# A change to a kernel

A Trainium2 kernel in raw Bass. Each change is traced through the code before it is run; then its result is given, and at the end why.

## The inputs

From the reference program:

~~~python
D_MODEL = 1024
BATCH = 1
SEQ = 512
DEPTH = 1
D_MIX = D_MODEL
D_RWKV = D_MIX // 2
D_S5 = D_MIX - D_RWKV
RWKV_HEAD = 64
N_RWKV_HEADS = D_RWKV // RWKV_HEAD
LORA_W = 64
LORA_A = 64
LORA_G = 128
S5_CH = 16
N_S5_GROUPS = D_S5 // S5_CH
S5_STATE = 64
D_FF = ((8 * D_MODEL // 3 + 255) // 256) * 256
D_SHIFT = 3 * D_RWKV + LORA_W + LORA_A + LORA_G
D_IN = D_SHIFT + D_S5
NORM_EPS = 1e-6
LNX_EPS = 64e-5
DT_MIN = 1e-3
DT_MAX = 1e-1
DEPTH_2 = 2
GROUP_WIDTH = D_MODEL // 2
D_MIX_2 = 3 * GROUP_WIDTH
BLOCK = 128
RMS_EPS = 1e-6
NEG_INF = -1e30
MLA_HEADS = 8
MLA_NOPE_DIM = 64
MLA_ROPE_DIM = 32
MLA_QK_DIM = MLA_NOPE_DIM + MLA_ROPE_DIM
MLA_V_DIM = 64
MLA_Q_LORA = 256
MLA_KV_LORA = 128
ROPE_THETA = 10000.0
CONV_DIM = GROUP_WIDTH
CONV_WIDTH = 3
SWA_HEADS = 8
SWA_KV_HEADS = 2
SWA_GROUP = SWA_HEADS // SWA_KV_HEADS
SWA_HEAD_DIM = 64
SWA_WINDOW = 128
IN_COLS = sum(IN_SPLITS)
_drawn_inputs = setup_inputs
def setup_inputs(seed=0):
    out = dict(first_inputs(seed))
    for name, value in second_inputs(seed + 1).items():
        if name != "x":
            out[name + "_2"] = value
    return out
def setup_inputs(seed=0):
    import zlib
    import numpy as np
    out = dict(_drawn_inputs(seed))
    spreads = {}
    factors = {'b_ada': 2.753,
     'rw_a0': 4.243,
     'rw_lnx_w': 3.896,
     'rw_lnx_b': 8.0,
     's5_a_re': 8.0,
     's5_b_glu': 8.0,
     'norm_g_2': 2.782,
     'mla_q_a_norm_2': 8.0,
     'mla_kv_a_norm_2': 8.0,
     'mla_q_norm_2': 8.0,
     'mla_k_norm_2': 8.0,
     'swa_q_norm_2': 8.0,
     'swa_k_norm_2': 8.0,
     'swa_sinks_2': 4.698}
    for name, (base, spread) in spreads.items():
        noise = np.random.default_rng([zlib.crc32(name.encode()), seed]).standard_normal(out[name].shape)
        drawn = base * np.exp(spread * noise) if base else spread * noise
        out[name] = __import__('jax').numpy.asarray(drawn.astype(out[name].dtype))
    for name, factor in factors.items():
        out[name] = (out[name] * factor).astype(out[name].dtype)
    return out
~~~

## The kernel

This version passes the check below. Parts that the changes do not touch are left out, as marked.

~~~python
import math
import numpy as np
import concourse.bass as bass
from concourse import mybir
from contextlib import ExitStack
F32 = mybir.dt.float32
F32R = mybir.dt.float32r
ALU = mybir.AluOpType
ACT = mybir.ActivationFunctionType
AX = mybir.AxisListType
T = 512
NT = 8
# ... lines 13 to 28 left out
PCOLS = {}
# ... lines 30 to 42 left out
CC = {}
# ... lines 44 to 91 left out
    def inc(self, *events):
        self.n += self.step
        for event in events:
            self.at[event] = self.n
        return self.sem, self.step
SOFAR = "all that was signalled so far"
class Count:
    def then_inc(self, *a, **kw):
        return self
    wait_ge = matmul = transpose = activation = tensor_tensor = tensor_scalar = then_inc
    scalar_tensor_tensor = tensor_copy = tensor_reduce = tensor_tensor_scan = then_inc
    reciprocal = memset = dma_start = then_inc
class Plan:
    def __init__(self, nc, d, out):
        self.nc, self.d, self.out = nc, d, out
        self.signals, self.bank, self.order, self.tiles = {}, {}, [], {}
        self.whole = set()
    def s(self, name, step=1):
        if name not in self.signals:
            self.signals[name] = Signal(name, step)
        return self.signals[name]
# ... lines 113 to 125 left out
        self.X = put("X", NT * T).reshape([128, NT, T])
# ... lines 127 to 132 left out
        self.nst = put("nst", 612)
# ... lines 134 to 141 left out
    def kc(self, i):
        s, _ = CC["k"]
        return self.cst[:, s + i:s + i + 1]
    def pc(self, name, i=0, n=1):
        s, _ = PCOLS[name]
        return self.par[:, s + i:s + i + n]
# ... lines 148 to 171 left out
    def views(self):
        R = self.region
        self.cact32 = self.nst[:, 8:264].rearrange("p (r c) -> p r c", c=32)
        self.one_sc = self.nst[:, 536:544]
        self.homes = [*(R(4 * i, 1024) for i in range(7)), R(88, 1024), *(R(52 + 4 * i, 1024) for i in range(7)),
                      self.H[:, 6:8, :].rearrange("p a t -> p (a t)")]
# ... lines 178 to 183 stand in the diff
        self.s5p = R(38, 4, 256)
# ... lines 185 to 193 left out
        low, high = self.X[:, 0:4, :], self.X[:, 4:8, :]
# ... lines 195 to 210 left out
        self.M, self.LT, self.KA, self.KR, self.MT = (R(x, 4, 512) for x in (52, 60, 68, 76, 84))
# ... lines 212 to 222 left out
        self.ntmp = {"h1": R(28, 3, 512), "h2": R(120, 3, 512), "f": R(120, 3, 512), "g": R(126, 3, 512),
                     "l1": R(67, 3, 512)}
        self.lw, self.c2 = R(109.5, 2560), R(24, NC2)
        self.RT = R(33, 4, 4, 2, 16)
        self.G, self.L, self.LST = R(0, 12, 512), R(37, 3, 512), R(35.5, 352)
        self.LSQ, self.KRf, self.KRt = R(75, 3, 512), R(81, 512)[0:32], R(35, 4, 32)
# ... lines 229 to 235 left out
        self.SV, self.WT_ = R(105.5, 4, 128), R(95.5, 4, 640)
        self.WSQ = [R(119.5, 640), R(122, 640)]
        self.SQT = [R(x, 512) for x in (37, 39, 41, 33, 107.5)]
        self.YC, self.CU, self.CH = R(119.5, 4, 512), R(127.5, 516), R(129.75, 512)
# ... lines 240 to 252 left out
    def wait_ge(self, s, event):
        value = s.n if event is SOFAR else s.at[event] if s.sem is not None else s.at.get(event, 1)
        if self.passed.get(s.name, 0) < value:
            self.passed[s.name] = value
            self.e.wait_ge(s.sem, value)
    def ahead(self):
        u = self.block // 8
        for x in (u, u + 1):
            if x not in self.begun and x not in self.k.whole and x < UNITS:
                self.begun.add(x)
                self.unit(x)
    def blocks(self, n):
        for _ in range(n):
            if self.block % 8 == 0:
                self.ahead()
            self.block += 1
            if self.block % 8 == 0 and self.block // 8 - 1 in self.k.whole:
                self.whole_done(self.block // 8 - 1)
    def units(self, n):
        for _ in range(n):
# ... lines 273 to 289 left out
        for _ in range(n):
# ... lines 291 to 295 left out
    def dense_tiles(self, n, parts, rows=8, also=()):
        also = iter(also)
        self.ahead()
        next(parts)
        next(parts)
        for r in range(rows):
            if r < rows - 2:
                next(parts)
            self.blocks(n)
            next(also, None)
# ... lines 306 to 309 left out
class Tensor(Engine):
# ... lines 311 to 314 left out
        self.D = k.s("dense")
# ... lines 316 to 326 left out
        bank, emptied = self.free.pop(0)
        for s, event in emptied:
            self.wait_ge(s, event)
        self.k.bank[use] = bank
        return bank
    def give(self, use, *emptied):
        self.free.append((self.k.bank[use], emptied))
# ... lines 334 to 357 left out
    def dense_rows(self, tiles, ready, M=None, rows=range(8)):
        k = self.k
        for r in rows:
            for j, (name, n) in enumerate(tiles):
                ps = k.bank[name, n] if r else self.take((name, n))
                w = self.weights((name, n, r))
                for s, event in ready[r]:
                    self.wait_ge(s, event)
                m = M[j] if M else 128
                ins = self.mms(ps[0:m, :], [x[:, 0:m] for x in w], k.Hs[r], r == 0, r == 7)
                self.used(ins, *([(name, n)] if r == 7 else []))
# ... lines 369 to 375 stand in the diff
        self.ada_sum(0)
        self.dense_rows(tiles, ready, rows=range(3))
        self.ada_units(1, range(8))
        self.dense_rows(tiles, ready, rows=range(3, 4))
        self.ada_sum(1)
        self.dense_rows(tiles, ready, rows=range(4, 8))
# ... lines 382 to 385 left out
        self.play(MIX, r=self.rwkv(), s=s5, a=self.ada_columns(), g=self.group_norm(), o=self.begin_outs())
# ... lines 387 to 401 stand in the diff
        self.wait_ge(k.s("cst", 16), 0)
        for r in range(8):
            self.wait_ge(k.s("norm_sq"), ("h1", r))
            self.mm(ps[:, :], k.C("ones"), k.ntmp["h1"][:, r % 3, :], r == 0, r == 7).then_inc(*k.s("norm_pe").inc(("h1", "sq", r)))
        self.give(("h1", "sums"), (k.s("norm_act"), ("h1", "ln")))
# ... lines 407 to 427 left out
        ps = self.take(("ada", g))
# ... lines 429 to 443 left out
    def token_sums(self, name):
        k = self.k
        ps = self.take((name, "sums"))
        self.wait_ge(k.s("norm_acc"), (name, 7))
        for q in range(4):
            ins = self.mm(ps[:, q:q + 1], k.ntmp[name][:, 2, q * 128:q * 128 + 128], k.C("ones")[:, 0:1], q == 0, True)
        ins.then_inc(*k.s("norm_pe").inc((name, "sums")))
    def spread(self, name):
        k = self.k
        ps = self.take((name, "spread"))
        self.wait_ge(k.s("norm_dve"), (name, "diag"))
        for q in range(4):
            ins = self.mm(ps[:, q * 128:q * 128 + 128], k.C("ones"), k.diag[:, q, :], q == 0, True)
        ins.then_inc(*k.s("norm_pe").inc((name, "spread")))
    def norm(self, name):
        v = self.k.s("norm_dve")
        self.token_sums(name)
# ... lines 461 to 476 stand in the diff
        self.wait_ge(k.s("tab"), "end")
# ... lines 478 to 525 left out
        for _ in range(1 + 7 + 7 + 2):
# ... lines 527 to 556 left out
        ps = self.take("s5norm")
# ... lines 558 to 797 left out
        ps = self.take((name, n))
# ... lines 799 to 825 left out
    def out_one(self):
# ... lines 827 to 829 left out
        for r in range(4):
            for n in range(4):
                w = self.weights(("out", n, r))
                for s, event in each[r]:
                    self.wait_ge(s, event)
# ... lines 835 to 841 left out
# ... lines 842 to 848 stand in the diff
                    ps = self.take((name, n))
                    self.dense((name, n), [(name, n, r) for r in range(8)], k.Hs, ps[:, :])
# ... lines 851 to 856 left out
    def layer(self, l):
# ... lines 858 to 867 left out
        for n in range(8):
# ... lines 869 to 873 left out
            self.give((o, n), (k.s("x3"), (l, n)))
# ... lines 875 to 884 stand in the diff
        ps = self.take((l, "lsum"))
# ... lines 886 to 892 left out
        self.give((l, "lsum"), (dve, (l, "mean")))
        ps = self.take((l, "ropet"))
        self.wait_ge(act, (l, "rope"))
# ... lines 896 to 902 stand in the diff
# ... lines 903 to 987 left out
    def proj(self, l, n, *emptied):
        k = self.k
        ps = self.take((self.name, n))
        self.dense((self.name, n), [(self.name, n, r) for r in range(8)], k.Hs, ps[:, :])
        self.give((self.name, n), *emptied)
    def dense_rest(self, l):
        k = self.k
# ... lines 995 to 1001 stand in the diff
# ... lines 1002 to 1004 left out
            self.used(ins, *([(l, "wq")] if r == 7 else []))
# ... lines 1006 to 1019 left out
        def gate():
# ... lines 1021 to 1023 left out
        for _ in range(2):
            gate()
            yield
        gate()
        yield
        self.window_t(l)
# ... lines 1030 to 1042 stand in the diff
        for n in range(4):
# ... lines 1044 to 1108 left out
class Vector(Engine):
    def tt(self, out, a, b, op):
        return self.e.tensor_tensor(out=out, in0=a, in1=b, op=op)
    def ts(self, out, a, s1, op0, s2=None, op1=None):
        if s2 is None:
            return self.e.tensor_scalar(out=out, in0=a, scalar1=s1, scalar2=None, op0=op0)
        return self.e.tensor_scalar(out=out, in0=a, scalar1=s1, scalar2=s2, op0=op0, op1=op1)
    def stt(self, out, a, s, b, op0, op1):
        return self.e.scalar_tensor_tensor(out=out, in0=a, scalar=s, in1=b, op0=op0, op1=op1)
    def cp(self, out, a):
        return self.e.tensor_copy(out, a)
    def low(self, out, src, hi):
        return self.tt(out, src, hi.bitcast(F32), ALU.subtract)
    def unit(self, u):
        k = self.k
        hi, lo = k.wpair(u)
# ... lines 1125 to 1128 left out
    def program(self):
        k = self.k
        D = k.s("dense")
        self.wait_ge(k.s("in0", 16), "par")
        tables = self.s5_tables()
        for _ in range(14):
# ... lines 1135 to 1158 left out
        self.ts(k.one_sc, k.ada[:, 32:40], 1.0, ALU.add).then_inc(*k.s("norm_sc").inc(1))
        self.add_square("h2", 7)
        self.dense_tiles(4, self.norm_apply("h2", [k.one_sc[:, r:r + 1] for r in range(8)],
                                            [k.ada[:, 24 + r:25 + r] for r in range(8)]))
        self.ffn()
        for l in range(2):
            self.layer(l)
            x3 = k.s("x3")
# ... lines 1167 to 1176 stand in the diff
        tmp, acc = k.ntmp[name], k.s("norm_acc")
        if r == 0:
            return
        self.wait_ge(k.s("norm_sq"), (name, r))
        if r > 1:
            self.wait_ge(acc, (name, r - 1))
        self.tt(tmp[:, 2, :], tmp[:, 2, :], tmp[:, r % 2, :], ALU.add).then_inc(*acc.inc((name, r)))
    def first_parts(self):
        k = self.k
        act, dve = k.s("norm_act"), k.s("norm_dve")
        root = k.ntmp["h1"][:, 2, :]
        for r in range(8):
# ... lines 1189 to 1197 left out
            self.wait_ge(act, ("h1", "hi", r))
            self.wait_ge(dve, ("h1", "x", r))
            self.stt(lo, x, k.ada[:, r:r + 1], hi.bitcast(F32), ALU.add, ALU.subtract).then_inc(*dve.inc(("h1", "lo", r)))
            yield
    def diag(self, name, before, r):
        k = self.k
        if before:
            self.wait_ge(k.s("norm_pe"), (before, "spread"))
# ... lines 1206 to 1270 stand in the diff
        self.wait_ge(k.s("cols_pe"), g)
        self.tt(k.ada[:, o:o + 4], ps[:, 0:4], k.pc("b_ada", o, 4), ALU.add).then_inc(*a.inc(("shift", g)))
        self.stt(k.one_sc[:, o:o + 4], ps[:, 4:8], 1.0, k.pc("b_ada", 8 + o, 4), ALU.add, ALU.add).then_inc(*a.inc(g))
# ... lines 1274 to 1289 left out
    def s5_tables(self):
        k = self.k
        tab, act = k.s("tab"), k.s("tab_act")
        dt, xr, mag, xi, kf, r, sn, cs, den, pr_, cr, ci, t1, t2, t3, t4, cc = k.sm[:17]
# ... lines 1294 to 1304 left out
        M = 12582912.0
# ... lines 1306 to 1352 left out
        for lo, n in ((1, 1), (2, 2), (4, 4)):
# ... lines 1354 to 1366 left out
        for lo, n in ((1, 1), (2, 2), (4, 4)):
# ... lines 1368 to 1390 left out
        for dst, n, p0, p1, a, b, op in (
                (VT[:, :, 0], 8, PR, PI, BB[:, 0], BB[:, 1], ALU.subtract),
                (VT[:, :, 1], 8, PR, PI, BB[:, 1], BB[:, 0], ALU.add),
                (W[:, 0], 9, PR, PI, cre, cim, ALU.subtract),
                (W[:, 1], 9, k.NPI, PR, cre, cim, ALU.subtract)):
# ... lines 1396 to 1444 left out
        for _ in range(4):
# ... lines 1446 to 1484 left out
        for _ in range(4 + 1):
# ... lines 1486 to 1589 left out
        before = k.s("gram_pool")
# ... lines 1591 to 1660 left out
    def ffn(self):
        k = self.k
        D, act, dve, pool = k.s("dense"), k.s("ffn_act"), k.s("ffn_dve"), k.s("ffn_pool")
        for n in range(DFF_T):
            if n >= 2:
                self.blocks(16)
            self.wait_ge(D, ("up", n))
            self.wait_ge(act, ("gate", n))
            if n >= 2:
                self.wait_ge(act, ("hi", n - 2))
# ... lines 1671 to 1685 stand in the diff
# ... lines 1686 to 1697 left out
    def gated(self, l, ms):
        k = self.k
        for m in ms:
# ... lines 1701 to 1703 left out
            else:
                self.wait_ge(k.s("rest_dve"), (l, "yc", m - 4))
            src = k.SO[:, m - 8, :] if m >= 8 else k.YC[:, m - 4, :]
            self.tt(k.G[:, m, :], k.G[:, m, :], src, ALU.mult).then_inc(*k.s("gate_dve").inc((l, "y", m)))
            self.out_split(l, m)
    def latents(self, l):
# ... lines 1710 to 1720 stand in the diff
        k = self.k
        pe, act, dve, pool = k.s("qk_pe"), k.s("qk_act"), k.s("qk_dve"), k.s("qk_pool")
        ST = k.LST
        h96 = lambda ps: ps[:, 0:384].rearrange("p (h d) -> p h d", h=4)
        h64 = lambda ps: ps[:, :].rearrange("p (h d) -> p h d", d=64)
        bc = lambda ap, n: ap.unsqueeze(2).broadcast_to((128, ap.shape[1], n))
# ... lines 1727 to 1740 left out
            self.e.tensor_reduce(out=s_, in_=sq, op=ALU.add, axis=AX.X).then_inc(*dve.inc((l, "sums", q)))
# ... lines 1742 to 1808 left out
# ... lines 1809 to 1817 stand in the diff
            if r % 2:
                yield
# ... lines 1820 to 1835 stand in the diff
        gate(2)
        yield
        gate(3)
        yield
        CU, YC = k.CU, k.YC
# ... lines 1841 to 1853 stand in the diff
            self.stt(y, CU[:, 2:514], k.pc(f"cw{l}", 8 + j), y, ALU.mult, ALU.add).then_inc(*dve.inc((l, "tap2", j)))
            yield
# ... lines 1856 to 1864 stand in the diff
# ... lines 1865 to 1933 left out
class Scalar(Engine):
    def af(self, out, a, f, bias=None, scale=1.0, acc=None):
        kw = {} if bias is None else {"bias": bias}
        if acc is not None:
            kw["accum_out"] = acc
        return self.e.activation(out, a, f, scale=scale, **kw)
    def cp(self, out, a):
        return self.e.activation(out, a, ACT.Copy)
    def unit(self, u):
        k = self.k
        hi, _ = k.wpair(u)
# ... lines 1945 to 1951 left out
    def program(self):
# ... lines 1953 to 1956 left out
        for _ in self.s5_tables():
# ... lines 1958 to 1979 left out
        self.dense_tiles(4, self.norm_apply("h2", [k.ada[:, 24 + r:25 + r] for r in range(8)]))
        self.ffn()
        for l in range(2):
# ... lines 1983 to 1985 left out
            for n in range(8):
# ... lines 1987 to 1994 stand in the diff
    def square(self, name, r, src, *when, gain=None):
        k = self.k
        tmp = k.ntmp[name]
        for s, event in when:
            self.wait_ge(s, event)
        if r > 2:
            self.wait_ge(k.s("norm_acc"), (name, r - 2))
        self.af(tmp[:, r % 2, :] if r else tmp[:, 2, :], src, ACT.Square,
                scale=1.0 if gain is None else gain).then_inc(*k.s("norm_sq").inc((name, r)))
    def first_root(self):
        k = self.k
        pe, act, tmp = k.s("norm_pe"), k.s("norm_act"), k.ntmp["h1"]
# ... lines 2007 to 2016 left out
    def first_parts(self):
        k = self.k
        for r in range(8):
            self.wait_ge(k.s("norm_dve"), ("h1", "x", r))
            self.af(k.Hs[r][0], k.ntmp["h1"][:, r % 2, :], ACT.Identity, bias=k.ada[:, r:r + 1]).then_inc(
                *k.s("norm_act").inc(("h1", "hi", r)))
            yield
    def norm_root(self, name, r):
# ... lines 2025 to 2047 stand in the diff
        if g in (1, 4, 5):
            self.wait_ge(k.s("cols_pe"), {1: 0, 4: 2, 5: 3}[g])
        for h in (0, 1):
            self.cp(k.cols[g][:, h * 512:h * 512 + 512], k.bank["col", g, h][:, :]).then_inc(*k.s("ada_act").inc(("cols", g, h)))
# ... lines 2052 to 2118 left out
        for _ in range(1 + 7 + 7 + 2):
# ... lines 2120 to 2148 left out
        tmp = k.rtmp
# ... lines 2150 to 2282 left out
    def ffn(self):
        k = self.k
        D, act, dve, pool = k.s("dense"), k.s("ffn_act"), k.s("ffn_dve"), k.s("ffn_pool")
        for n in range(DFF_T):
# ... lines 2287 to 2294 left out
            self.wait_ge(dve, ("up", n))
            self.cp(k.FG[n][0], k.GT[n % 2]).then_inc(*act.inc(("hi", n)))
# ... lines 2297 to 2301 left out
                self.squares_two(n - 1)
# ... lines 2303 to 2310 stand in the diff
        rest = self.dense_rest(l)
# ... lines 2312 to 2319 left out
    def out_split(self, l, m):
# ... lines 2321 to 2328 left out
            self.wait_ge(k.s("win_pe"), (l, "so", 3))
# ... lines 2330 to 2344 stand in the diff
            self.af(k.LSQ[:, n, :], ps[:, :], ACT.Square).then_inc(*act.inc((l, "sq", n)))
            self.af(k.L[:, n, :], ps[:, :], ACT.Copy,
                    scale=k.pc(f"qan{l}", n) if n < 2 else k.pc(f"kvan{l}")).then_inc(*act.inc((l, "lat", n)))
        self.wait_ge(D, (name, 3))
# ... lines 2349 to 2356 stand in the diff
        h96 = lambda ps: ps[:, 0:384].rearrange("p (h d) -> p h d", h=4)
        h64 = lambda ps: ps[:, :].rearrange("p (h d) -> p h d", d=64)
        def transposes(q):
            for w in range(2):
                self.wait_ge(pe, (l, "t", q, w, 1))
                self.af((k.KT, k.QT)[w][0:96, 4:8, q * 128:q * 128 + 128],
                        k.bank[l, "t", q, w, 1][0:96, :].rearrange("p (h t) -> p h t", h=4), ACT.Copy,
                        scale=k.pc(f"{'kq'[w]}n{l}")[0:96]).then_inc(*act.inc((l, "t", q, w, 1)))
        for q in range(4):
# ... lines 2366 to 2381 left out
            self.af(v, s_, ACT.Sqrt).then_inc(*act.inc((l, "sqrt", q)))
            yield
            if q:
                transposes(q - 1)
# ... lines 2386 to 2392 stand in the diff
        k = self.k
# ... lines 2394 to 2396 left out
        def A(h):
# ... lines 2398 to 2401 left out
            for q in (3, 2, 0, 1):
                b, o = S_AT[q]
                n = 128 * (q + 1)
                self.af(k.PB[h % 2][:, P_AT[q]:P_AT[q] + n], k.bank[l, "s", h, b][:, o:o + n], ACT.Exp,
                        bias=nm[:, q:q + 1], scale=sc, acc=rs[:, q:q + 1]).then_inc(*act.inc((l, "exp", h, q)))
# ... lines 2407 to 2420 left out
    def dense_rest(self, l):
# ... lines 2422 to 2433 stand in the diff
            if r % 2:
# ... lines 2435 to 2447 stand in the diff
            yield
        self.blocks(8)
        yield
        self.window_t(l)
# ... lines 2452 to 2468 stand in the diff
        yield
# ... lines 2470 to 2486 left out
    def window_t(self, l):
        k = self.k
        pe, act = k.s("win_pe"), k.s("win_act")
        for n in range(5):
            self.wait_ge(pe, (l, "wt", n))
            self.af(k.SQT[n], k.bank[l, "wt", n][:, :], ACT.Copy,
                    scale=k.pc(f"sqn{l}" if n < 4 else f"skn{l}")).then_inc(*act.inc((l, "wt", n)))
# ... lines 2494 to 2527 left out
class Pool(Engine):
    def tt(self, out, a, b, op):
        return self.e.tensor_tensor(out=out, in0=a, in1=b, op=op)
    def ts(self, out, a, s1, op0):
        return self.e.tensor_scalar(out=out, in0=a, scalar1=s1, scalar2=None, op0=op0)
    def low(self, out, src, hi):
        return self.tt(out, src, hi.bitcast(F32), ALU.subtract)
# ... lines 2535 to 2553 left out
        for _ in range(2 + 4 + 1 + 7 + 7 + 2 + 4 + 2 + 1 + 4 + 1):
# ... lines 2555 to 2598 left out
        for _ in range(16):
            yield
    def layer(self, l):
# ... lines 2602 to 2609 left out
        for i, (tb, lo) in enumerate(((cs, 0), (cs, 16), (sn, 0), (sn, 16))):
# ... lines 2611 to 2621 stand in the diff
        self.out_split(l, 1)
# ... lines 2623 to 2626 left out
    def out_split(self, l, m):
        k = self.k
        self.wait_ge(k.s("y_act"), (l, "hi", m))
        self.low(k.Y[m][1], k.G[:, m, :], k.Y[m][0]).then_inc(*k.s("y_pool").inc((l, "lo", m)))
    def qk(self, l):
# ... lines 2632 to 2634 left out
        for q in range(4):
# ... lines 2636 to 2642 stand in the diff
            yield
# ... lines 2644 to 2646 left out
            self.tt(kq[:, 0, :, 64:96], kr, v.unsqueeze(2).broadcast_to((128, 8, 32)), ALU.mult).then_inc(
                *pool.inc((l, "kr", q)))
            yield
            x1, x2 = kq[:, :, :, 64:80], kq[:, :, :, 80:96]
# ... lines 2651 to 2677 left out
        for _ in range(10):
# ... lines 2679 to 2792 left out
        for _ in range(8):
# ... lines 2794 to 2807 left out
        for _ in range(4):
# ... lines 2809 to 2815 left out
        for _ in range(7 + 7 + 2 + 4):
# ... lines 2817 to 2906 left out
        both = np.concatenate([f("mla_k_norm_2")[l][64:], f("mla_q_norm_2")[l][64:]])
# ... lines 2908 to 2975 left out
~~~

## The check

Each version is built for the chip and then run in the instruction-level simulator with its race detector on. The run must end, and the outputs must be finite and agree with the reference within bounds. A version can fail by a data race, a semaphore race, a deadlock, NaN or inf, wrong values, a read of memory that it has not written, or a refusal by the build. The simulator fills memory that was never written with NaN and refuses most reads of bytes that still belong to an earlier tile.

## Change 1, to the kernel above

~~~diff
--- before.py
+++ after.py
@@ -178,6 +178,8 @@
         self.omm, self.omk = self.nst[:, 544:558], self.nst[:, 560:564]
         self.GC = self.nst[:, 572:604].rearrange("p (n c) -> p n c", n=4)
         self.r_, self.r2_, self.re_ = self.nst[:, 0:4], self.nst[:, 4:8], self.nst[:, 608:612]
+        self.gg, self.e2, self.q2 = self.nst[:, 544:552], self.nst[:, 552:556], self.nst[:, 560:564]
+        self.RR, self.RF = self.nst[:, 8:520], R(129.75, 512)
         self.diag = self.nst[:, 8:520].rearrange("p (q t) -> p q t", q=4)
         self.Xk = [self.X[:, n, :] for n in range(8)]
         self.Hs = [[self.HR[:, n, :], self.pair(0, 132.25 + 2 * n)[1]] for n in range(8)]
@@ -369,7 +371,7 @@
     def program(self):
         k = self.k
         tiles = [("in", n) for n in FIRST]
-        ready = self.split_h("h1", True)
+        ready = self.split_h("h1")
         k.order += [("ada", n, r) for g in (0, 1) for r in range(8) for n in ADA[g]]
         self.norm_first()
         self.ada_units(0, range(8))
@@ -387,15 +389,11 @@
         self.out_one()
         self.norm("h2")
         self.ffn()
-        self.norm_two()
         for l in range(2):
-            if l == 1:
-                self.norm("l1")
             self.layer(l)
-    def split_h(self, name, shifted):
-        k = self.k
-        a, v, p = k.s("norm_act"), k.s("norm_dve"), k.s("norm_pool")
-        return [[(a, (name, "hi", r)), (v if shifted or r % 2 == 0 else p, (name, "lo", r))] for r in range(8)]
+    def split_h(self, name):
+        k = self.k
+        return [[(k.s("norm_act"), (name, "hi", r)), (k.s("norm_dve"), (name, "lo", r))] for r in range(8)]
     def norm_first(self):
         k = self.k
         ps = self.take(("h1", "sums"))
@@ -461,16 +459,6 @@
         self.give((name, "sums"), (v, (name, "mean")))
         self.spread(name)
         self.give((name, "spread"), (v, (name, "x", 7)))
-    def norm_two(self):
-        v = self.k.s("norm_dve")
-        self.token_sums("f")
-        self.token_sums("g")
-        self.give(("f", "sums"), (v, ("f", "mean")))
-        self.give(("g", "sums"), (v, ("g", "mean")))
-        self.spread("f")
-        self.spread("g")
-        self.give(("f", "spread"), (v, ("g", "x", 7)))
-        self.give(("g", "spread"), (v, ("g", "x", 7)))
     def s5_matrices(self):
         k = self.k
         pe, act = k.s("mat_pe"), k.s("mat_act")
@@ -842,7 +830,7 @@
     def ffn(self):
         k = self.k
         act, dve, pool = k.s("ffn_act"), k.s("ffn_dve"), k.s("ffn_pool")
-        self.dense_rows([("gate", 0), ("up", 0), ("gate", 1), ("up", 1)], self.split_h("h2", True))
+        self.dense_rows([("gate", 0), ("up", 0), ("gate", 1), ("up", 1)], self.split_h("h2"))
         for n in range(DFF_T):
             for name, s in (("gate", act), ("up", dve)):
                 if n >= 2:
@@ -875,10 +863,18 @@
     def latents(self, l):
         k = self.k
         pe, act, dve = k.s("lat_pe"), k.s("lat_act"), k.s("lat_dve")
-        ready = self.split_h("l1", False) if l else [
-            [(k.s("norm_act"), ("g", "hi", r)), (k.s("norm_pool") if r % 2 else k.s("norm_dve"), ("g", "lo", r))]
-            for r in range(8)]
-        self.dense_rows([(self.name, n) for n in range(4)], ready, [128, 128, 128, 32])
+        na, nd = k.s("norm_act"), k.s("norm_dve")
+        names = ("l1",) if l else ("f", "g")
+        ready = [[(na, (names[-1], "hi", r)), (nd, (names[-1], "lo", r))] for r in range(8)]
+        tiles, M = [(self.name, n) for n in range(4)], [128, 128, 128, 32]
+        self.dense_rows(tiles, ready, M, range(4))
+        for name in names:
+            self.token_sums(name)
+            self.give((name, "sums"), (nd, (name, "mean")))
+        self.dense_rows(tiles, ready, M, range(4, 8))
+        for name in names:
+            self.spread(name)
+            self.give((name, "spread"), (na, (name, "R")))
         for n in range(3):
             self.give((self.name, n), (act, (l, "lat", n)))
         self.give((self.name, 3), (act, (l, "rope")))
@@ -896,7 +892,7 @@
         for q in range(4):
             ins = self.e.transpose(ps[:, q * 32:q * 32 + 32], k.KRf[:, q * 128:q * 128 + 128], k.C("ident")[0:32, 0:32])
         ins.then_inc(*pe.inc((l, "ropet")))
-        self.give((l, "ropet"), (act, (l, "ropet")))
+        self.give((l, "ropet"), (dve, (l, "ropet")))
     def qk(self, l):
         k = self.k
         pe, act, dve = k.s("qk_pe"), k.s("qk_act"), k.s("qk_dve")
@@ -995,7 +991,7 @@
         act, dve = k.s("rest_act"), k.s("rest_dve")
         tok = lambda r, q: [x[:, q * 128:q * 128 + 128] for x in k.Hs[r]]
         for n in range(4):
-            self.proj(l, 4 + n, (act, (l, "g", n)))
+            self.proj(l, 4 + n, (dve, (l, "g", n)))
             yield
         hold = [self.take((l, "wq", q)) for q in range(4)]
         for r in range(8):
@@ -1030,13 +1026,13 @@
         gate()
         yield
         for j in range(4):
-            self.proj(l, 8 + j, (act, (l, "ch", j)))
+            self.proj(l, 8 + j, (dve, (l, "ch", j)))
             yield
             self.proj(l, 16 + j, (dve, (l, "cu", j)))
             yield
-            self.proj(l, 12 + j, (dve, (l, "yc", j)))
-            yield
-            self.proj(l, 20 + j, (act, (l, "g", 4 + j)))
+            self.proj(l, 12 + j, (dve, (l, "yr", j)))
+            yield
+            self.proj(l, 20 + j, (dve, (l, "g", 4 + j)))
             yield
         yield
         each = [[(k.s("y_act"), (l, "hi", r)), (k.s("y_pool") if r % 2 else k.s("y_dve"), (l, "lo", r))] for r in range(4)]
@@ -1167,10 +1163,13 @@
             for n in range(8):
                 self.blocks(8 if n < 4 else 12)
                 self.wait_ge(D, (f"o{l}", n))
+                self.wait_ge(k.s("norm_dve"), ("f", "x", n))
                 self.tt(k.Xk[n], k.bank[f"o{l}", n][:, :], k.Xk[n], ALU.add).then_inc(*x3.inc((l, n)))
                 if l == 0 and n:
+                    self.lower("l1", n - 1, k.pc("ng1", n - 1))
                     self.add_square("l1", n - 1)
             if l == 0:
+                self.lower("l1", 7, k.pc("ng1", 7))
                 self.add_square("l1", 7)
     def add_square(self, name, r):
         k = self.k
@@ -1206,65 +1205,70 @@
         self.wait_ge(k.s("norm_dve"), SOFAR)
         self.tt(k.diag, k.C("ident").unsqueeze(1).broadcast_to((128, 4, 128)),
                 r.unsqueeze(2).broadcast_to((128, 4, 128)), ALU.mult).then_inc(*k.s("norm_dve").inc((name, "diag")))
-    def norm_apply(self, name, gain, shift=None):
-        k = self.k
-        pe, act, dve, pool = k.s("norm_pe"), k.s("norm_act"), k.s("norm_dve"), k.s("norm_pool")
+    def norm_apply(self, name, gain, shift):
+        k = self.k
+        pe, act, dve = k.s("norm_pe"), k.s("norm_act"), k.s("norm_dve")
         r_ = k.r_
         self.wait_ge(pe, (name, "sums"))
         self.ts(r_, k.bank[name, "sums"][:, 0:4], 1.0 / 1024, ALU.mult, 1e-6, ALU.add).then_inc(*dve.inc((name, "mean")))
         self.wait_ge(act, (name, "sqrt"))
         self.e.reciprocal(r_, r_).then_inc(*dve.inc((name, "root")))
-        self.diag(name, {"h2": None, "l1": "g"}[name], r_)
+        self.diag(name, None, r_)
         self.wait_ge(pe, (name, "spread"))
         for r in range(8):
             x = k.ntmp[name][:, r % 2, :]
             hi, lo = k.Hs[r]
             if r >= 2:
                 self.wait_ge(act, (name, "hi", r - 2))
-                self.wait_ge(dve if shift or r % 2 == 0 else pool, (name, "lo", r - 2))
+                self.wait_ge(dve, (name, "lo", r - 2))
             self.stt(x, k.Xk[r], gain[r], k.bank[name, "spread"][:, :], ALU.mult, ALU.mult).then_inc(*dve.inc((name, "x", r)))
-            if shift:
-                self.wait_ge(act, (name, "hi", r))
-                self.wait_ge(dve, (name, "x", r))
-                self.stt(lo, x, shift[r], hi.bitcast(F32), ALU.add, ALU.subtract).then_inc(*dve.inc((name, "lo", r)))
-            elif r % 2 == 0:
-                self.wait_ge(act, (name, "hi", r))
-                self.low(lo, x, hi).then_inc(*dve.inc((name, "lo", r)))
-            yield
-    def norm_two_rows(self):
-        k = self.k
-        pe, act, dve, pool = k.s("norm_pe"), k.s("norm_act"), k.s("norm_dve"), k.s("norm_pool")
+            self.wait_ge(act, (name, "hi", r))
+            self.wait_ge(dve, (name, "x", r))
+            self.stt(lo, x, shift[r], hi.bitcast(F32), ALU.add, ALU.subtract).then_inc(*dve.inc((name, "lo", r)))
+            yield
+    def lower(self, name, r, gain):
+        k = self.k
+        self.wait_ge(k.s("norm_act"), (name, "hi", r))
+        hi, lo = k.Hs[r]
+        self.stt(lo, k.Xk[r], gain, hi.bitcast(F32), ALU.mult, ALU.subtract).then_inc(*k.s("norm_dve").inc((name, "lo", r)))
+    def token_factors(self, l):
+        k = self.k
+        pe, act, dve = k.s("norm_pe"), k.s("norm_act"), k.s("norm_dve")
         r_, r2, e_ = k.r_, k.r2_, k.re_
-        self.wait_ge(pe, ("f", "sums"))
-        self.ts(r_, k.bank["f", "sums"][:, 0:4], 1.0 / 1024, ALU.mult, 1e-6, ALU.add).then_inc(*dve.inc(("f", "mean")))
-        self.wait_ge(act, ("f", "sqrt"))
-        self.e.reciprocal(r_, r_).then_inc(*dve.inc(("f", "root")))
-        self.wait_ge(dve, ("f", "root"))
-        self.tt(e_, r_, r_, ALU.mult).then_inc(*dve.inc(("f", "square")))
-        self.wait_ge(dve, ("f", "square"))
-        self.wait_ge(pe, ("g", "sums"))
-        self.tt(r2, k.bank["g", "sums"][:, 0:4], e_, ALU.mult).then_inc(*dve.inc(("g", "scaled")))
-        self.wait_ge(dve, ("g", "scaled"))
-        self.ts(r2, r2, 1.0 / 1024, ALU.mult, 1e-6, ALU.add).then_inc(*dve.inc(("g", "mean")))
-        self.diag("f", "h2", r_)
-        self.wait_ge(act, ("g", "sqrt"))
-        self.e.reciprocal(r2, r2).then_inc(*dve.inc(("g", "root")))
-        self.diag("g", "f", r2)
-        self.wait_ge(pe, ("f", "spread"))
-        self.wait_ge(pe, ("g", "spread"))
-        for r in range(8):
-            X, x = k.Xk[r], k.ntmp["f"][:, r % 2, :]
-            hi, lo = k.Hs[r]
-            self.stt(X, X, k.pc("fgain", r), k.bank["f", "spread"][:, :], ALU.mult, ALU.mult).then_inc(*dve.inc(("f", "x", r)))
-            self.wait_ge(dve, ("f", "x", r))
-            if r >= 2:
-                self.wait_ge(act, ("g", "hi", r - 2))
-                self.wait_ge(pool if r % 2 else dve, ("g", "lo", r - 2))
-            self.stt(x, X, k.pc("ng0", r), k.bank["g", "spread"][:, :], ALU.mult, ALU.mult).then_inc(*dve.inc(("g", "x", r)))
-            if r % 2 == 0:
-                self.wait_ge(act, ("g", "hi", r))
-                self.low(lo, x, hi).then_inc(*dve.inc(("g", "lo", r)))
-            yield
+        first = "l1" if l else "f"
+        self.wait_ge(pe, (first, "sums"))
+        self.ts(r_, k.bank[first, "sums"][:, 0:4], 1.0 / 1024, ALU.mult, 1e-6, ALU.add).then_inc(*dve.inc((first, "mean")))
+        self.wait_ge(act, (first, "sqrt"))
+        self.e.reciprocal(r_, r_).then_inc(*dve.inc((first, "root")))
+        rt = r_
+        if not l:
+            self.wait_ge(dve, ("f", "root"))
+            self.tt(e_, r_, r_, ALU.mult).then_inc(*dve.inc(("f", "square")))
+            self.wait_ge(dve, ("f", "square"))
+            self.wait_ge(pe, ("g", "sums"))
+            self.tt(r2, k.bank["g", "sums"][:, 0:4], e_, ALU.mult).then_inc(*dve.inc(("g", "scaled")))
+            self.wait_ge(dve, ("g", "scaled"))
+            self.ts(r2, r2, 1.0 / 1024, ALU.mult, 1e-6, ALU.add).then_inc(*dve.inc(("g", "mean")))
+            self.diag("f", "h2", r_)
+            self.wait_ge(act, ("g", "sqrt"))
+            self.e.reciprocal(r2, r2).then_inc(*dve.inc(("g", "root")))
+            self.wait_ge(dve, ("g", "root"))
+            self.tt(r2, r2, r_, ALU.mult).then_inc(*dve.inc(("g", "both")))
+            rt = r2
+        self.wait_ge(dve, SOFAR)
+        self.tt(k.q2, rt, rt, ALU.mult).then_inc(*dve.inc((l, "factor")))
+        self.wait_ge(dve, (l, "factor"))
+        self.e.reciprocal(k.q2, k.q2).then_inc(*dve.inc((l, "inverse")))
+        self.wait_ge(dve, (l, "inverse"))
+        self.ts(k.e2, k.q2, 1e-6, ALU.mult).then_inc(*dve.inc((l, "e2")))
+        self.diag("l1" if l else "g", "g" if l else "f", rt)
+    def residual(self, r):
+        k = self.k
+        X = k.Xk[r]
+        self.wait_ge(k.s("norm_act"), ("f", "R"))
+        self.wait_ge(k.s("norm_sq"), ("g", r))
+        self.wait_ge(k.s("norm_dve"), ("g", "lo", r))
+        self.stt(X, X, k.pc("fgain", r), k.RF, ALU.mult, ALU.mult).then_inc(*k.s("norm_dve").inc(("f", "x", r)))
     def shift_scale(self, g):
         k = self.k
         ps, a, o = k.bank["ada", g], k.s("ada"), 4 * g
@@ -1671,15 +1675,18 @@
                 self.wait_ge(pool, ("lo", n - 2))
             self.tt(k.GT[n % 2], k.bank["up", n][:, :], k.SB[n % 2], ALU.mult).then_inc(*dve.inc(("up", n)))
         x2 = k.s("x2")
+        self.tt(k.gg, k.pc("fgain", 0, 8), k.pc("ng0", 0, 8), ALU.mult).then_inc(*k.s("norm_dve").inc("gg"))
         for n in range(8):
             self.blocks(DFF_T)
             self.wait_ge(D, ("down", n))
             self.stt(k.Xk[n], k.bank["down", n][:, :], k.ada[:, 40 + n:41 + n], k.Xk[n], ALU.mult, ALU.add).then_inc(*x2.inc(n))
             if n:
+                self.lower("g", n - 1, k.gg[:, n - 1:n])
                 self.add_square("f", n - 1)
                 self.add_square("g", n - 1)
         self.add_square("f", 7)
         self.add_square("g", 7)
+        self.lower("g", 7, k.gg[:, 7:8])
     def layer(self, l):
         k = self.k
         self.latents(l)
@@ -1710,11 +1717,21 @@
         k = self.k
         pe, act, dve = k.s("lat_pe"), k.s("lat_act"), k.s("lat_dve")
         ST = k.LST
-        self.dense_tiles(4, self.norm_apply("l1", [k.pc("ng1", r) for r in range(8)]) if l else self.norm_two_rows())
+        self.ahead()
+        for r in range(8):
+            self.blocks(4)
+            if r == 4:
+                self.token_factors(l)
+        rt = k.r_ if l else k.r2_
         ps = k.bank[l, "lsum"]
         self.wait_ge(pe, (l, "lsum"))
-        self.ts(ST[:, 0:4], ps[:, 0:4], 1.0 / 256, ALU.mult, 1e-6, ALU.add).then_inc(*dve.inc((l, "qmean")))
-        self.ts(ST[:, 4:8], ps[:, 4:8], 1.0 / 128, ALU.mult, 1e-6, ALU.add).then_inc(*dve.inc((l, "mean")))
+        self.wait_ge(k.s("norm_dve"), (l, "e2"))
+        self.stt(ST[:, 0:4], ps[:, 0:4], 1.0 / 256, k.e2, ALU.mult, ALU.add).then_inc(*dve.inc((l, "qmean")))
+        self.stt(ST[:, 4:8], ps[:, 4:8], 1.0 / 128, k.e2, ALU.mult, ALU.add).then_inc(*dve.inc((l, "mean")))
+        self.wait_ge(pe, (l, "ropet"))
+        self.wait_ge(k.s("norm_dve"), (l, "factor"))
+        self.tt(k.KRt, k.bank[l, "ropet"][:, 0:128].rearrange("p (q d) -> p q d", q=4),
+                rt.unsqueeze(2).broadcast_to((128, 4, 32)), ALU.mult).then_inc(*dve.inc((l, "ropet")))
         self.wait_ge(act, (l, "sqrt"))
         self.e.reciprocal(ST[:, 8:12], ST[:, 8:12]).then_inc(*dve.inc((l, "inv")))
     def qk(self, l):
@@ -1809,9 +1826,17 @@
     def dense_rest(self, l):
         k = self.k
         D, act, dve = k.s("dense"), k.s("rest_act"), k.s("rest_dve")
-        name = f"l{l}"
+        name, rt = f"l{l}", k.r_ if l else k.r2_
+        def scaled(m, dst, event):
+            self.wait_ge(D, (name, m))
+            self.wait_ge(k.s("norm_act"), ("l1" if l else "g", "R"))
+            self.tt(dst, k.bank[name, m][:, :], k.RR, ALU.mult).then_inc(*dve.inc(event))
         for n in range(4):
             self.blocks(8)
+            scaled(4 + n, k.G[:, n, :], (l, "g", n))
+            if not l:
+                self.residual(2 * n)
+                self.residual(2 * n + 1)
             yield
         for r in range(8):
             self.blocks(4)
@@ -1820,16 +1845,16 @@
         self.blocks(16)
         self.wait_ge(D, (l, "wq"))
         for q in (0, 2):
-            self.cp(k.WT_[:, q, 0:512], k.bank[l, "wq", q][:, :]).then_inc(*dve.inc((l, "wq", q)))
+            self.ts(k.WT_[:, q, 0:512], k.bank[l, "wq", q][:, :], rt[:, q:q + 1], ALU.mult).then_inc(*dve.inc((l, "wq", q)))
         self.wait_ge(D, (l, "wkv"))
         for j in range(2):
             v = k.bank[l, "wkv", j][:, :].rearrange("p (q w d) -> p q w d", q=2, w=2)
-            self.cp(k.WT_[:, 2 * j:2 * j + 2, 512:640], v[:, :, 0, :]).then_inc(*dve.inc((l, "wk", j)))
+            self.tt(k.WT_[:, 2 * j:2 * j + 2, 512:640], v[:, :, 0, :],
+                    rt[:, 2 * j:2 * j + 2].unsqueeze(2).broadcast_to((128, 2, 128)), ALU.mult).then_inc(*dve.inc((l, "wk", j)))
         yield
         def gate(n):
             self.blocks(8)
-            self.wait_ge(D, (name, 30 + n))
-            self.cp(k.G[:, 8 + n, :], k.bank[name, 30 + n][:, :]).then_inc(*dve.inc((l, "g", 8 + n)))
+            scaled(30 + n, k.G[:, 8 + n, :], (l, "g", 8 + n))
         for n, _ in enumerate(self.window_norm(l)):
             gate(n)
             yield
@@ -1841,13 +1866,15 @@
         self.e.memset(CU[:, 0:2], 0.0).then_inc(*dve.inc((l, "pad")))
         for j in range(4):
             self.blocks(8)
+            scaled(8 + j, k.CH, (l, "ch", j))
             yield
             self.blocks(8)
             y = YC[:, j, :]
             self.wait_ge(D, (name, 16 + j))
-            self.wait_ge(act, (l, "ch", j))
             self.wait_ge(dve, SOFAR)
-            self.tt(CU[:, 2:514], k.bank[name, 16 + j][:, :], k.CH, ALU.mult).then_inc(*dve.inc((l, "cu", j)))
+            self.tt(CU[:, 2:514], k.bank[name, 16 + j][:, :], k.CH, ALU.mult).then_inc(*dve.inc((l, "cr", j)))
+            self.wait_ge(dve, (l, "cr", j))
+            self.tt(CU[:, 2:514], CU[:, 2:514], k.RR, ALU.mult).then_inc(*dve.inc((l, "cu", j)))
             self.wait_ge(k.s("rest_pool"), (l, "tap", j))
             self.stt(y, CU[:, 1:513], k.pc(f"cw{l}", 4 + j), y, ALU.mult, ALU.add).then_inc(*dve.inc((l, "tap1", j)))
             self.wait_ge(dve, (l, "tap1", j))
@@ -1856,9 +1883,12 @@
             self.blocks(8)
             self.wait_ge(D, (name, 12 + j))
             self.wait_ge(dve, (l, "tap2", j))
-            self.tt(y, y, k.bank[name, 12 + j][:, :], ALU.mult).then_inc(*dve.inc((l, "yc", j)))
+            self.tt(y, y, k.bank[name, 12 + j][:, :], ALU.mult).then_inc(*dve.inc((l, "yr", j)))
+            self.wait_ge(dve, (l, "yr", j))
+            self.tt(y, y, k.RR, ALU.mult).then_inc(*dve.inc((l, "yc", j)))
             yield
             self.blocks(8)
+            scaled(20 + j, k.G[:, 4 + j, :], (l, "g", 4 + j))
             yield
         self.gated(l, range(4, 8))
         yield
@@ -1987,8 +2017,10 @@
                 self.blocks(8 if n < 4 else 12)
                 if l == 0 and n:
                     self.square("l1", n - 1, k.Xk[n - 1], (k.s("x3"), (0, n - 1)))
+                    self.high("l1", n - 1, k.pc("ng1", n - 1))
             if l == 0:
-                self.square("l1", 7, k.Xk[7], (k.s("x3"), (0, 7)))
+                self.high("l1", 7, k.pc("ng1", 7), (k.s("x3"), (0, 7)))
+                self.square("l1", 7, k.Xk[7])
     def norm_stats(self, i):
         k = self.k
         self.af(k.nst[:, 564 + i:565 + i], k.kc(EPS6), ACT.Sqrt)
@@ -2025,23 +2057,23 @@
         k = self.k
         self.wait_ge(k.s("norm_dve"), (name, "mean"))
         self.af(r, r, ACT.Sqrt).then_inc(*k.s("norm_act").inc((name, "sqrt")))
-    def norm_apply(self, name, shift=None):
+    def norm_apply(self, name, shift):
         k = self.k
         self.norm_root(name, k.r_)
         for r in range(8):
             x = k.ntmp[name][:, r % 2, :]
             self.wait_ge(k.s("norm_dve"), (name, "x", r))
-            ins = self.af(k.Hs[r][0], x, ACT.Identity, bias=shift[r]) if shift else self.cp(k.Hs[r][0], x)
-            ins.then_inc(*k.s("norm_act").inc((name, "hi", r)))
-            yield
-    def norm_two_rows(self):
-        k = self.k
-        self.norm_root("f", k.r_)
-        self.norm_root("g", k.r2_)
-        for r in range(8):
-            self.wait_ge(k.s("norm_dve"), ("g", "x", r))
-            self.cp(k.Hs[r][0], k.ntmp["f"][:, r % 2, :]).then_inc(*k.s("norm_act").inc(("g", "hi", r)))
-            yield
+            self.af(k.Hs[r][0], x, ACT.Identity, bias=shift[r]).then_inc(*k.s("norm_act").inc((name, "hi", r)))
+            yield
+    def high(self, name, r, gain, *when):
+        k = self.k
+        for s, event in when:
+            self.wait_ge(s, event)
+        self.af(k.Hs[r][0], k.Xk[r], ACT.Copy, scale=gain).then_inc(*k.s("norm_act").inc((name, "hi", r)))
+    def factors(self, name, dst):
+        k = self.k
+        self.wait_ge(k.s("norm_pe"), (name, "spread"))
+        self.cp(dst, k.bank[name, "spread"][:, :]).then_inc(*k.s("norm_act").inc((name, "R")))
     def ada_evict(self, g):
         k = self.k
         self.wait_ge(k.s("ada_pe"), ("cols", g))
@@ -2303,8 +2335,9 @@
         self.squares_two(7)
     def squares_two(self, r):
         k = self.k
-        self.square("f", r, k.Xk[r], (k.s("x2"), r), (k.s("ffn_pool"), ("lo", 21)))
-        self.square("g", r, k.Xk[r], (k.s("x2"), r), gain=k.pc("fgain", r))
+        self.high("g", r, k.gg[:, r:r + 1], (k.s("x2"), r), (k.s("norm_dve"), "gg"))
+        self.square("f", r, k.Xk[r], (k.s("ffn_pool"), ("lo", 21)))
+        self.square("g", r, k.Xk[r], gain=k.pc("fgain", r))
     def layer(self, l):
         k = self.k
         self.latents(l)
@@ -2330,15 +2363,24 @@
         self.cp(k.Y[m][0], k.G[:, m, :]).then_inc(*k.s("y_act").inc((l, "hi", m)))
     def gates(self, l, ms):
         k = self.k
-        raw = k.s("rest_act") if ms[0] == 4 else k.s("rest_dve")
         for m in ms:
-            self.wait_ge(raw, (l, "g", m))
+            self.wait_ge(k.s("rest_dve"), (l, "g", m))
             self.af(k.G[:, m, :], k.G[:, m, :], ACT.Silu).then_inc(*k.s("gate_act").inc((l, "g", m)))
     def latents(self, l):
         k = self.k
         D, pe, act, dve = k.s("dense"), k.s("lat_pe"), k.s("lat_act"), k.s("lat_dve")
         name = f"l{l}"
-        self.dense_tiles(4, self.norm_apply("l1") if l else self.norm_two_rows())
+        self.ahead()
+        for r in range(8):
+            self.blocks(4)
+            if r == 4 and l:
+                self.norm_root("l1", k.r_)
+            elif r == 4:
+                self.norm_root("f", k.r_)
+                self.norm_root("g", k.r2_)
+        if not l:
+            self.factors("f", k.RF)
+        self.factors("l1" if l else "g", k.RR)
         for n in range(3):
             ps = k.bank[name, n]
             self.wait_ge(D, (name, n))
@@ -2349,8 +2391,6 @@
         self.cp(k.KRf, k.bank[name, 3][0:32, :]).then_inc(*act.inc((l, "rope")))
         self.wait_ge(dve, (l, "mean"))
         self.af(k.LST[:, 8:12], k.LST[:, 4:8], ACT.Sqrt).then_inc(*act.inc((l, "sqrt")))
-        self.wait_ge(pe, (l, "ropet"))
-        self.cp(k.KRt, k.bank[l, "ropet"][:, 0:128].rearrange("p (q d) -> p q d", q=4)).then_inc(*act.inc((l, "ropet")))
     def qk(self, l):
         k = self.k
         pe, act, dve = k.s("qk_pe"), k.s("qk_act"), k.s("qk_dve")
@@ -2386,7 +2426,7 @@
             yield
         transposes(3)
         for n in range(4):
-            self.wait_ge(k.s("rest_act"), (l, "g", n))
+            self.wait_ge(k.s("rest_dve"), (l, "g", n))
             self.af(k.G[:, n, :], k.G[:, n, :], ACT.Silu).then_inc(*k.s("gate_act").inc((l, "g", n)))
         yield
     def heads(self, l):
@@ -2422,12 +2462,9 @@
         k = self.k
         D, act, dve = k.s("dense"), k.s("rest_act"), k.s("rest_dve")
         name = f"l{l}"
-        def copy(m, dst, event):
-            self.wait_ge(D, (name, m))
-            self.cp(dst, k.bank[name, m][:, :]).then_inc(*act.inc(event))
+        rt = k.r_ if l else k.r2_
         for n in range(4):
             self.blocks(8)
-            copy(4 + n, k.G[:, n, :], (l, "g", n))
             yield
         for r in range(8):
             self.blocks(4)
@@ -2435,13 +2472,16 @@
                 yield
         self.blocks(16)
         self.wait_ge(k.s("qk_dve"), (l, "sums", 3))
+        self.wait_ge(k.s("norm_dve"), (l, "factor"))
         for q in (1, 3):
             self.wait_ge(D, (l, "wq"))
-            self.cp(k.WT_[:, q, 0:512], k.bank[l, "wq", q][:, :]).then_inc(*act.inc((l, "wq", q)))
+            self.af(k.WT_[:, q, 0:512], k.bank[l, "wq", q][:, :], ACT.Copy, scale=rt[:, q:q + 1]).then_inc(
+                *act.inc((l, "wq", q)))
         for j in range(2):
             v = k.bank[l, "wkv", j][:, :].rearrange("p (q w d) -> p q w d", q=2, w=2)
             self.wait_ge(dve, (l, "wk", j))
-            self.cp(k.SV[:, 2 * j:2 * j + 2, :], v[:, :, 1, :]).then_inc(*act.inc((l, "wv", j)))
+            for q in (2 * j, 2 * j + 1):
+                self.af(k.SV[:, q, :], v[:, q - 2 * j, 1, :], ACT.Copy, scale=rt[:, q:q + 1]).then_inc(*act.inc((l, "wv", j)))
         yield
         for part in self.window_norm(l):
             self.blocks(8)
@@ -2452,17 +2492,9 @@
         self.blocks(8)
         yield
         for j in range(4):
-            self.blocks(8)
-            self.wait_ge(dve, (l, "cu", j - 1) if j else (l, "pad"))
-            copy(8 + j, k.CH, (l, "ch", j))
-            yield
-            self.blocks(8)
-            yield
-            self.blocks(8)
-            yield
-            self.blocks(8)
-            copy(20 + j, k.G[:, 4 + j, :], (l, "g", 4 + j))
-            yield
+            for _ in range(4):
+                self.blocks(8)
+                yield
         self.gates(l, range(4, 8))
         for m in range(4, 8):
             self.out_split(l, m)
@@ -2611,11 +2643,6 @@
             self.tt(RT[:, i], tb.unsqueeze(2).broadcast_to((128, 4, 2, 16)),
                     gr[:, :, lo:lo + 16].unsqueeze(1).broadcast_to((128, 4, 2, 16)), ALU.mult).then_inc(
                 *k.s("qk_pool").inc((l, "rt")))
-        name = "l1" if l else "g"
-        tmp = k.ntmp["l1" if l else "f"]
-        for r in range(1, 8, 2):
-            self.wait_ge(k.s("norm_act"), (name, "hi", r))
-            self.low(k.Hs[r][1], tmp[:, r % 2, :], k.Hs[r][0]).then_inc(*k.s("norm_pool").inc((name, "lo", r)))
         rest = self.dense_rest(l)
         self.weave((self.qk(l), 3), (self.some(rest, 4), 1))
         self.weave((self.heads(l), 1), (self.some(rest, 19), 1))
@@ -2636,7 +2663,7 @@
             kq, sq = k.KQ[q % 2], k.QSQ[q % 2]
             kr = k.KRt[:, q, :].unsqueeze(1).broadcast_to((128, 8, 32))
             v = k.LST[:, 104 + 16 * q:112 + 16 * q]
-            self.wait_ge(k.s("lat_act"), (l, "ropet"))
+            self.wait_ge(k.s("lat_dve"), (l, "ropet"))
             if q >= 2:
                 self.wait_ge(dve, (l, "sums", q - 2))
             self.tt(sq[:, 0, :, 64:96], kr, kr, ALU.mult).then_inc(*pool.inc((l, "sqr", q)))
~~~

### Trace

1. Hunks in order.
- Views: `gg`, `e2`, `q2` on nst 544:552, 552:556, 560:564; `RR` on nst 8:520 (the bytes of `diag`); `RF` on `R(129.75, 512)` (the bytes of `CH`).
- Tensor: `split_h` waits only on norm_act and norm_dve; `norm_two` and `norm("l1")` go; `latents` takes sums after rows 0-3 and spreads after rows 4-7; several `give` events move to dve.
- Vector: `lower`, `token_factors`, `residual`; scaled evictions of G, CH, WT_, KRt; CU and YC get a second multiply.
- Scalar: `high`, `factors`; scaled WT_ and SV; CH, G and KRt copies go.
- Pool: the odd `lo` loop goes; qk waits on lat_dve.

2. Algebra. Projections now use X·gg without the token factor rt. `gg` is fgain·ng0 and rt is rf·rg (`self.tt(r2, r2, r_, ALU.mult)`). The latent mean must become mean + 1e-6/rt²; `q2` = rt², reciprocal, times 1e-6 gives `e2`, which the stt adds. KRt, WT_ and SV multiply by rt per token; G and CH by RR; CU by CH and RR; YC by the raw bank and RR. The conv factors each receive one RR. Where the left-out qk lines use the latent means is unseen, but all raw latents lack the same rt, so a ratio of them is unchanged.

3. Is `gg` ready? DVE writes it before the down loop; ACT's first `high` waits `(k.s("norm_dve"), "gg")`, and `lower` waits `(name, "hi", r)`, which follows it. The tenants `omm`/`omk` belong to an earlier phase; their last reads lie in left-out lines.

4. Do early `Hs` writes in ffn meet reads of h2? `high("g", 0)` waits x2 0, and x2 0 waits D ("down", 0). TensorE issues every gate and up matmul before the downs, and the Trainium skill says matmuls start and complete in program order, so the h2 reads are over. All of FG but its last tile was written while h2 was still being read, so those tiles cannot share those bytes.

5. Layer 0's out phase writes `Hs` for l1 behind x3 (0, r), which waits D ("o0", r). The projections that read Hs precede that. Whether `Y`, still read by later o0 matmuls, shares bytes with Hs is in left-out lines; nothing printed says so.

6. Does Vector stall the weights it must prepare? `token_factors` runs at r == 4, after 20 blocks, and `diag("g", "f", rt)` waits for spread f, which TensorE issues after all 32 blocks. Take a start B that is a multiple of 8. `ahead` at B starts two units (16 blocks), at B+8 the third, at B+16 the fourth, so blocks up to B+31 are begun before the stall. With B ≡ 4 the last four would be missing.

7. Which B holds? Layer 0's count is 32 + 32 + 32 + 16 + 32 + 128 + 16 (the early out rows) + 80 = 368 = 46·8, so layer 1 keeps layer 0's alignment. Ffn is 44·8 + 8·22 = 528, also a multiple of 8; the input and out projections come in eights. The ada share is partly unseen, but its tiles come in eight rows. Unit 3 is therefore begun. Scalar runs the same 20 blocks before `norm_root`, so its half is begun too.

8. The handshake itself: PE sums f, g; DVE mean f; ACT sqrt f; DVE root, square, scaled, g mean, diag f; ACT sqrt g; DVE root, both, factor. Scalar waits for f mean, then for g mean, which needs its own f sqrt, already issued. PE finishes rows 4-7, spreads f; DVE writes diag g; PE spreads g. No cycle.

9. PSUM slots in layer 0's latents: four banks hold dense tiles, two take sums, two take spreads. Nothing waits on a bank that only a later PE instruction could release; in layer 0 the lsum bank comes from a sums slot emptied by `mean`.

10. `RR` over `diag`: ACT writes RR after norm_pe (g, "spread"), so PE has read diag. In layer 1 DVE rewrites diag after its own layer 0 RR reads; VectorE's queue is FIFO, and those reads fed the layer 0 outputs that PE has since consumed. ACT's old RR write was awaited through `("g", "R")`.

11. `RF` spans 129.75-131.75 and `ntmp["g"]` spans 126-132, so its accumulator at 130-132 is overwritten. Is token_sums g still reading it? The write waits norm_pe ("f", "spread"), and sums g is issued before that on PE, with a lower count. RF's eight reads finish in the first four parts of dense_rest (`residual(2 * n)`, `2 * n + 1`), before CH on the same engine. Where KQ and QSQ lie is left out.

12. `residual` overwrites X: readers are ACT's high, square f, square g and DVE's lower. It waits norm_sq (g, r), the last of the three on ACT's FIFO, then norm_dve (g, "lo", r). x3's add then waits ("f", "x", n). In layer 1 that value is already passed.

13. KRt: DVE waits pe ropet and (l, "factor"), writes, and signals lat_dve; Pool waits on exactly that. One PSUM input, one SBUF input: legal. Pool's removed loop waited only for hi; its lo writes now come from DVE, and `ready` names norm_dve.

14. rt on ACT: `wait_ge(k.s("norm_dve"), (l, "factor"))` precedes the WT_ and SV scales, and factor follows `both` through SOFAR. SV signals (l, "wv", j) twice; `inc` keeps the last count, so a waiter waits for both halves. ACT touches wkv after (l, "wk", j), so the two engines do not collide there.

15. CU: tt, wait "cr", tt in place, then Pool's tap is awaited before tap1. YC: "yr" then "yc", and `gated` waits "yc". CH is written and read on DVE, with SOFAR between; the removed ACT wait on "cu" guarded only ACT's write. Yields per j remain four on each side, so the weaves keep their pace.

16. Weighing: no fault follows from printed lines. The riskiest access is RF over the g accumulator, closed by the wait on ("f", "spread"); next is the stall at r == 4, closed by `for x in (u, u + 1)`. Unseen overlaps of Y or KQ remain the main doubt. The version is expected to pass.

Verdict before the run: it passes the check (chance of passing: 70 in 100).

### Result

The version passed the check. It also gave the right result on a Trainium2 chip.

## Why change 1 passed

A near version deadlocked:

~~~text
DeadlockException: Deadlock detected!
simulate(): machine quiescent with 19 timeline(s) still parked — deadlock:
  core 0 I-10228: parked on SemWait { wait: SyncWait { sync_type: semaphore, id: 105, ant_name: Some("s_norm_pe"), wait_mode: sem_ge_imm, wait_value: Some(13), wait_reg: None }, receive_overhead_ns: 11 }
  core 0 I-12451: parked on SemWait { wait: SyncWait { sync_type: semaphore, id: 105, ant_name: Some("s_norm_pe"), wait_mode: sem_ge_imm, wait_value: Some(13), wait_reg: None }, receive_overhead_ns: 8 }
[cut]
~~~

From that version to this one:

~~~diff
--- before.py
+++ after.py
@@ -1721,5 +1721,5 @@
         for r in range(8):
             self.blocks(4)
-            if r == 3:
+            if r == 4:
                 self.token_factors(l)
         rt = k.r_ if l else k.r2_
@@ -2374,7 +2374,7 @@
         for r in range(8):
             self.blocks(4)
-            if r == 3 and l:
+            if r == 4 and l:
                 self.norm_root("l1", k.r_)
-            elif r == 3:
+            elif r == 4:
                 self.norm_root("f", k.r_)
                 self.norm_root("g", k.r2_)
~~~

The riskiest place is `token_factors(0)`. `self.diag("g", "f", rt)` makes Vector wait for `("f", "spread")`, which TensorE issues only after `self.dense_rows(tiles, ready, M, range(4, 8))`, at the end of 32 blocks. Vector's share of those weights must therefore be started before it stalls. `ahead` starts units u and u+1, and after the first call in `latents` it runs only when `blocks` is about to walk a block from a multiple of 8.

With `if r == 4:`, 20 blocks have been walked from an aligned start. The passes at 0, 8 and 16 start four units, which is all 32 blocks. With `if r == 3:`, 16 blocks are walked and the pass at 16 has not yet run, so only three units, 24 blocks, are started. TensorE then lacks the last eight blocks, Vector waits for the spread, and the ring closes.

The message fits. On `s_norm_pe` the printed increments are eight for h1, two for h2, then f sums 11, g sums 12 and f spread 13. The two parked waits for 13 are likely Vector in `diag` and Scalar in `factors("f", k.RF)`; the message does not name them. The deciding rule comes from the code: one engine's program order, with unit work issued by `ahead`. Layer 1's `diag` waits for the earlier g spread, so it has no such stall.

The trace in hindsight. The forecast was right. Step 6 decided it: it counted the units started before the stall and reached all 32 blocks; the near version's run confirms that this count is the margin. Step 7's alignment rests partly on left-out lines, among them the ada blocks and the 16 blocks of the early out rows; step 3's tenants of `gg` and the layouts of Y and KQ in steps 5 and 11 were also unseen. The pass shows that none of these broke this simulator run, and the chip result was right as well. Step 16 put RF ahead of the stall as the riskiest access, though the stall is the place where the near version broke.

To carry over. When a wait is moved into a loop that also starts prefetched work for another engine, count the units already started at that point against every unit the other engine needs before it can signal, remembering that a lookahead at a boundary runs only on the next call.
